# A change to a kernel

A Trainium2 kernel in raw Bass for eight cores. Each change is traced through the code before it is run; then its result is given, and at the end why.

## The inputs

From the reference program:

~~~python
D_MODEL = 1024
BATCH = 16
SEQ = 2048
DEPTH = 1
MOBA_HEADS = 8
MOBA_HEAD_DIM = 64
MOBA_BLOCK = 256
MOBA_TOPK = 3
MOBA_Q_CHUNK = 16
MOBA_WIDTH = MOBA_HEADS * MOBA_HEAD_DIM
DIFF_HEADS = 4
DIFF_HEAD_DIM = 64
DIFF_Q_BLOCK = 128
DIFF_WIDTH = DIFF_HEADS * 2 * DIFF_HEAD_DIM
N_BRANCHES = 2
IN_COLS = 3 * MOBA_WIDTH + 3 * DIFF_WIDTH + N_BRANCHES * D_MODEL
D_FF = -(-8 * D_MODEL // (3 * 256)) * 256
NORM_EPS = 1e-6
SUBLN_EPS = 1e-5
ALIBI_MAX_BIAS = 8.0
NEG = -1e30
def setup_inputs(seed: int = 0) -> dict:
    key = jax.random.key(seed)
    ks = jax.random.split(key, 17)
    L, D = DEPTH, D_MODEL
    def normal(k, shape, scale):
        return jax.random.normal(k, shape, dtype=jnp.float32) * scale
    def gain(k, n):
        return 1.0 + normal(k, (L, n), 0.05)
    return {
        'x': normal(ks[0], (BATCH, SEQ, D), 1.0),
        'norm_mix_pre_g': gain(ks[1], D),
        'w_in': normal(ks[2], (L, D, IN_COLS), D ** -0.5),
        'w_branch_a': normal(ks[3], (L, MOBA_WIDTH, D), MOBA_WIDTH ** -0.5),
        'w_branch_b': normal(ks[4], (L, DIFF_WIDTH, D), DIFF_WIDTH ** -0.5),
        'lam_q1': normal(ks[5], (L, DIFF_HEAD_DIM), 0.1),
        'lam_k1': normal(ks[6], (L, DIFF_HEAD_DIM), 0.1),
        'lam_q2': normal(ks[7], (L, DIFF_HEAD_DIM), 0.1),
        'lam_k2': normal(ks[8], (L, DIFF_HEAD_DIM), 0.1),
        'diff_subln_g': gain(ks[9], 2 * DIFF_HEAD_DIM),
        'w_out': normal(ks[10], (L, D, D), D ** -0.5),
        'norm_mix_post_g': gain(ks[11], D),
        'norm_ffn_pre_g': gain(ks[12], D),
        'w_gate': normal(ks[13], (L, D, D_FF), D ** -0.5),
        'w_up': normal(ks[14], (L, D, D_FF), D ** -0.5),
        'w_down': normal(ks[15], (L, D_FF, D), D_FF ** -0.5),
        'norm_ffn_post_g': gain(ks[16], D),
    }
~~~

## The kernel

This version passes the check below. Parts that the changes do not touch are left out, as marked.

~~~python
import numpy as np
import ml_dtypes
import concourse.bass as bass
import concourse.mybir as mybir
from concourse.bass_utils import run_bass_kernel_spmd
F32 = mybir.dt.float32
BF16 = mybir.dt.bfloat16
AF = mybir.ActivationFunctionType
ALU = mybir.AluOpType
AX = mybir.AxisListType
T = 2048
D = 1024
DFF = 2816
NF = DFF // 128
NFP = NF // 2
NEGM = -30000.0
NPB = 5
MBANK = ((0, 1, 5, 2), (3, 4, 6, 7))
LOWEST = -3.0e38
class Arena:
    def __init__(self, nc, base, top):
        self.nc = nc
        self.ptr = (base + 31) // 32 * 32
        self.top = top
        self.n = 0
    def alloc(self, name, shape, dtype):
        nbytes = 2 if dtype == BF16 else 4
        sz = nbytes
        for s in shape[1:]:
            sz *= s
        off = self.ptr
        self.ptr = (off + sz + 31) // 32 * 32
        assert self.ptr <= self.top, ("SBUF overflow", name, self.ptr, self.top)
        self.n += 1
        return self.nc.alloc_sbuf_tensor_at("%s_%d" % (name, self.n), list(shape), dtype, offset=off)
    def mark(self):
        return self.ptr
    def reset(self, m):
        self.ptr = m
def _alibi_slopes():
    n = 12
    slopes = 2.0 ** (-8.0 * np.arange(1, n + 1) / n)
    diff_idx = np.arange(4) * 3 + 2
    moba_idx = np.setdiff1d(np.arange(n), diff_idx)
    return slopes[moba_idx].astype(np.float32), slopes[diff_idx].astype(np.float32)
# ... lines 46 to 50 left out
    hi = (256 * (pos // 256)).astype(np.float32)
    lo = (pos % 256).astype(np.float32)
# ... lines 53 to 79 left out
def is_diff(g):
    return g % 2 == 0
def head_slot(g):
    return 4 + g // 2 if is_diff(g) else g // 2
class Unit:
    def __init__(self, g, mp, c, n, ch):
        self.g, self.mp, self.c, self.n, self.ch = g, mp, c, n, ch
        self.first, self.last = n == 0, n == c
        self.parts = [(0, 0, 256), (256, 128, 128)] if n == c else [(0, 0, 256), (256, 0, 256)]
        self.width = 384 if n == c else 512
def group_units(g):
    return [Unit(g, mp, c, n, 16 * g + 8 * mp + c) for mp in range(2) for c in range(8) for n in range(c + 1)]
UNITS = [u for g in range(8) for u in group_units(g)]
NU = len(UNITS)
CHUNK_END = [0] * 128
for _i, _u in enumerate(UNITS):
    CHUNK_END[_u.ch] = _i + 1
AHEAD = 2
PARTS = {"q": 4, "k": 4, "v": 8}
SINGLE = ("ks", "gi", "gm", "gr", "mt", "yt", "nt")
EMPTIED_BY_DVE = ("ks", "gi", "gm", "gr", "nt")
def is_pass(step):
    return step[0] in PARTS or step[0] in SINGLE
def pass_key(step):
    return step[:3] if step[0] in PARTS else step
def opens(step):
    return step[0] in SINGLE or (step[0] in PARTS and step[3] == 0)
def closes(step):
    return step[0] in SINGLE or (step[0] in PARTS and step[3] == PARTS[step[0]] - 1)
def proj(kind, g, c):
    return [(kind, g, c, p) for p in range(PARTS[kind])]
def guard(g, a, qts):
    return [("gr", g, a, qt, pc) for qt in qts for pc in range(qt // 4 + 1)]
def spread(steps, lo, hi):
    return [(lo + (hi - lo) * i / len(steps), st) for i, st in enumerate(steps)]
def early_steps():
    slots = [[] for _ in range(32)]
    passes = [proj(kind, 0, c) for c in range(4) for kind in "qk"] + [proj("v", 0, c) for c in range(4)]
    for i, steps in enumerate(passes):
        slots[i if i < 8 else 2 * i - 8] += steps
    for half, lo, hi in ((0, 5, 13), (1, 14, 30)):
        steps = guard(0, 0, range(8 * half, 8 * half + 8))
        for i, st in enumerate(steps):
            slots[lo + (hi - lo) * i // len(steps)].append(st)
        slots[hi].append(("nm", 0, 0, half))
        slots[hi + 1].append(("mt", 0, 0, half))
    return slots
EARLY_SLOTS = early_steps()
EARLY = [st for slot in EARLY_SLOTS for st in slot]
class Pass:
    def __init__(self, eng, bank, prev):
        self.eng, self.bank, self.prev, self.number = eng, bank, prev, 0
def columns(n):
    return 0.0035 + 0.000416 * n
class Schedule:
    SEM, TO_PSUM = 0.10, 0.27
    ACT_LEAD, DVE_LEAD, READY = 0.31, 1.14, 0.02
    PROJ_EARLY, OTHER_EARLY = 11.06, 29.0
    def __init__(self, first):
        self.first = first
        self.order, self.table, self.count = [], {}, {"act": 0, "dve": 0}
        self.pe, self.busy = 0.0, {"act": 0.0, "dve": 0.0, "pool": 0.0}
        self.done = {("nm", -1, 0, 0): 0.0}
        self.free, self.holder = {5: 0.0, 6: 0.0, 7: 0.0}, {5: None, 6: None, 7: None}
        self.later = []
        if not first:
            self.take_early()
    def register(self, step, bank):
        key = pass_key(step)
        eng = "dve" if step[0] in EMPTIED_BY_DVE else "act"
        self.table[key] = Pass(eng, bank, self.holder[bank])
        self.holder[bank] = key
    def number(self, step):
        n = self.table[pass_key(step)]
        self.count[n.eng] += 1
        n.number = self.count[n.eng]
    def take_early(self):
        bank = 7
        for step in EARLY:
            if is_pass(step):
                if opens(step):
                    bank = 13 - bank
                    self.register(step, bank)
                if closes(step):
                    self.number(step)
                    self.done[pass_key(step)] = 0.0
            else:
                self.done[step] = 0.0
        for half in range(2):
            self.done["rows", 0, 0, half] = 0.0
    def needs(self, step):
        kind = step[0]
        if kind == "qk":
            u = UNITS[step[1]]
            out = [("exp", step[1] - 3)] if step[1] >= 3 else []
            return out + ([("rows", u.g, u.mp, u.c // 4)] if u.n == 0 else [])
        if kind == "pv":
            u = UNITS[step[1]]
            out = [("exp", step[1]), ("v", u.g, u.n // 2)]
            return out + ([("fin", u.ch - 2)] if u.first and u.ch >= 2 else [])
        if kind in PARTS:
            _, g, c, part = step
            if part:
                return []
            out = [("qk" if kind != "v" else "pv", 72 * (g - 1) - 1)] if g >= 2 else []
            return out + [("nt", r) for r in range(4 * c, 4 * c + 4) if self.first] + [("wsl", g)]
        if kind == "ks":
            return [("hs", 7)] if self.first else []
        if kind == "gi":
            return [("ks", step[1]), ("q", step[1], step[3]), ("bias", step[1])]
        if kind == "gm":
            return [("gi",) + step[1:]]
# ... lines 192 to 210 left out
    def start(self, step):
        t = self.pe
        for key in self.needs(step):
            if key not in self.done:
                return None
            t = max(t, self.done[key])
        return max(t, min(self.free.values())) if opens(step) else t
    def after(self, eng, t, dur):
        self.busy[eng] = max(self.busy[eng], t) + dur
        return self.busy[eng] + self.SEM
    def bias_rows(self, g):
        done = self.done
        if 2 <= g < 8 and ("mt", g - 1, 0, 1) in done and ("qk", 72 * (g - 1) - 1) in done:
            done["bias", g] = max(done["mt", g - 1, 0, 1], done["qk", 72 * (g - 1) - 1]) + 4.5
    def place(self, step):
        self.order.append(step)
        done, kind, t = self.done, step[0], self.start(step)
# ... lines 228 to 256 left out
        else:
# ... lines 258 to 267 left out
            if closes(step):
                self.number(step)
                dur = {"q": 1.19, "k": 1.19, "v": 0.6, "mt": 0.27, "yt": 0.6, "gr": 0.155 + 0.00105 * width,
                       "ks": 0.3, "nt": 1.03}.get(kind, 0.69)
                end = self.after(n.eng, self.pe + self.TO_PSUM, dur)
                self.free[n.bank] = end
                done[pass_key(step)] = self.after(n.eng, 0.0, 0.55) if kind == "ks" else end
                if kind == "mt":
                    done[("rows",) + step[1:]] = end + 3.6
                    if step[2:] == (0, 1):
                        self.bias_rows(step[1] + 1)
                if kind == "nt":
                    done["read", step[1]] = self.pe
    def queues(self):
        done = self.done
        qs = {name: [] for name in ("nx", "nt", "hs", "proj", "gate", "gr", "yt", "qk", "pv")}
        for g in range(8):
            done["wsl", g] = 0.0
        if self.first:
            qs["nx"] = [(-99, ("nx", r)) for r in range(16)]
            qs["nt"] = [(-99, ("nt", r)) for r in range(16)]
            qs["hs"] = [(2 * n, ("hs", n)) for n in range(8)]
            done["wsl", 0], done["wsl", 1], done["bias", 0], done["bias", 1] = 16.0, 30.0, 28.0, 60.0
            qs["proj"] += [(-8, st) for c in range(4) for kind in "qkv" for st in proj(kind, 0, c)]
        else:
            done["wsl", 1], done["bias", 0], done["bias", 1] = 8.0, 0.0, 4.0
        for g in range(8):
            at = 72 * (g - 1)
            if g >= 1:
                qk = [st for c in range(4) for kind in "qk" for st in proj(kind, g, c)]
                qs["proj"] += spread(qk, at + 0.5, at + 29.85)
                qs["proj"] += spread([st for c in range(4) for st in proj("v", g, c)], at + 29.85, at + 66.71)
            if not is_diff(g):
                qs["gate"].append((at + 3.2, ("ks", g)))
                for a, lag in ((0, 37.3), (1, 41.8)):
                    for i, c in enumerate((2, 3)):
                        qs["gate"] += [(at + lag + 0.9 * i, ("gi", g, a, c)), (at + lag + 2.2 + 0.9 * i, ("gm", g, a, c))]
            for a in range(2):
                if g == 0 and a == 0 and not self.first:
                    continue
                begin = -60 if g == 0 and a == 0 else at + 36.0 if a == 0 else at + 72.1
                for half, lo, hi in ((0, 0.0, 11.0), (1, 11.0, 35.5)):
                    steps = guard(g, a, range(8 * half, 8 * half + 8))
                    qs["gr"] += spread(steps, begin + lo, begin + hi) if begin > -60 else [(-6, st) for st in steps]
                    qs["gr"] += [(begin + hi, ("nm", g, a, half)), (begin + hi + 1.6, ("mt", g, a, half))]
            lag = 6.3 if is_diff(g) else 3.3
            qs["yt"] += [(at + 72 + (36 + (b + 1) * (2 * b + 3) if b < 3 else 72) + lag, ("yt", g, b)) for b in range(4)]
        qs["gate"].sort(key=lambda p: p[0])
        qs["yt"].sort(key=lambda p: p[0])
        qs["yt"].pop()
        qs["qk"] = [(i - AHEAD, ("qk", i)) for i in range(NU)]
        qs["pv"] = [(i, ("pv", i)) for i in range(NU)]
        return qs
    def rank(self, name, step, late):
        if step[0] == "mt":
            return 100
        if name == "nt":
            return 90
        if name == "qk":
            return late + (50 if self.busy["act"] - self.pe < self.ACT_LEAD else 5)
        if name == "gr":
            return late + (35 if self.busy["dve"] - self.pe < self.DVE_LEAD else 3.2)
        return late + 40 if name == "pv" else late + 30 if name in ("gate", "yt") else 0.88 * late + 10
    def beside(self, qs, i):
# ... lines 332 to 334 left out
        if qs["nx"]:
            r = qs["nx"][0][1][1]
            waiting = qs["nt"] and ("hn", qs["nt"][0][1][1]) in self.done
            if (r < 2 or ("nt", r - 2) in self.table) and not (6 + 2.7 * r > self.pe + 3 and waiting):
                self.place(qs["nx"].pop(0)[1])
                moved = True
# ... lines 341 to 350 left out
        qs = self.queues()
# ... lines 352 to 385 left out
SCHEDULES = [Schedule(True).run(), Schedule(False).run()]
# ... lines 387 to 406 left out
def ffn_steps(early):
    return ffn_order(0, False) + ffn_order(1, early)
def row_loads(nseq):
    out = []
    for seq in range(nseq):
        out += [("o", seq, k) for k in range(16)]
        for half in range(2):
            if seq + 1 < nseq:
                out += [("n", seq + 1, 8 * half + k) for k in range(8)]
            out += [("f", seq, 8 * half + k) for k in range(8)]
    return out
def build(nseq=2):
    nc = bass.Bass("TRN2", target_bir_lowering=False)
    def din(name, shape, dt=F32):
        return nc.dram_tensor(name, list(shape), dt, kind="ExternalInput").ap()
# ... lines 422 to 440 left out
    y = nc.dram_tensor("y", [nseq, T, D], F32, kind="ExternalOutput").ap()
    x1s = nc.dram_tensor("x1s", [nseq, T, D], F32).ap()
    w_in_r = w_in.rearrange("(kc p) n -> p kc n", p=128)
    w_in_r4 = w_in.rearrange("(kc p) (a n) -> p kc a n", p=128, n=128)
# ... lines 445 to 451 left out
    ps = nc.alloc_psum_tensor("ps", [128, 8, 512], F32)
# ... lines 453 to 460 left out
    XIN = [ar.alloc("xin", [128, D], F32) for _ in range(3)]
    junk = ar.alloc("junk", [128, D], BF16)
    SSN, SSO, SSH, SSF = ([ar.alloc(nm, [128, 2], F32) for _ in range(4)] for nm in ("ssn", "sso", "ssh", "ssf"))
    TST = [ar.alloc("tst", [128, D], F32) for _ in range(2)]
    GB = ar.alloc("gain_ffn", [128, D], F32)
    norm_mark = ar.mark()
    HN = [ar.alloc("hn", [128, D], BF16) for _ in range(2)]
    GA = ar.alloc("gain_mix", [128, D], F32)
    norm_end = ar.mark()
    ar.reset(norm_mark)
    WSL = [ar.alloc("wsl", [128, 8, 384], BF16)]
# ... lines 472 to 478 left out
    REG = [ar.alloc("reg", [128, 8, T], BF16) for _ in range(2)]
# ... lines 480 to 484 left out
    WGU = [ar.alloc("wgu", [128, 8, 512], BF16) for _ in range(2)]
    sg_mark = ar.mark()
    SG = [ar.alloc("sg", [128, 512], F32) for _ in range(2)]
    ar.reset(wgu_mark)
    QK = [[ar.alloc("qk", [128, T], BF16) for _ in range(4)]]
    assert ar.mark() == sg_mark
    VV = [ar.alloc("vv", [128, 16, 130], BF16)]
# ... lines 492 to 494 left out
    PBF = [ar.alloc("pbf", [128, 512], BF16) for _ in range(NPB)]
# ... lines 496 to 499 left out
    YG = [ar.alloc("yg", [128, 16, 128], BF16) for _ in range(2)]
# ... lines 501 to 504 left out
    ind = [ar.alloc("ind", [65, 512], BF16) for _ in range(4)]
# ... lines 506 to 519 left out
    WM = [ar.alloc("wm", [128, 24, 128], BF16) for _ in range(2)]
    XFIRST = XIN + TST
# ... lines 522 to 526 left out
    HNF = [ar.alloc("hn_first", [128, D], BF16) for _ in range(2)]
    GAF = ar.alloc("gain_first", [128, D], F32)
    ar.reset(work)
    mT = ar.alloc("mT", [128, 8, T], BF16)
    SA = [ar.alloc("sa", [128, 512], F32) for _ in range(2)]
    SB_ = [ar.alloc("sb", [128, 512], F32) for _ in range(2)]
    assert ar.mark() <= merge_end
    TA = [TST[0][:, 512 * i:512 * i + 512] for i in range(2)]
    TB = [TST[1][:, 512 * i:512 * i + 512] for i in range(2)]
    FFN = [ffn_steps(seq + 1 < nseq) for seq in range(nseq)]
    PLAN = [SCHEDULES[min(seq, 1)] for seq in range(nseq)]
    BASE = [{"act": sum(p.count["act"] for p in PLAN[:seq]), "dve": sum(p.count["dve"] for p in PLAN[:seq])}
            for seq in range(nseq + 1)]
    LOADS = row_loads(nseq)
    LOAD = {what: i for i, what in enumerate(LOADS)}
    sem = nc.alloc_semaphore
# ... lines 543 to 555 left out
    s_hn = sem("normed_rows")
    s_tr = sem("transposed")
    s_trc = sem("transposes_copied")
    s_vv1 = sem("ones_beside_v")
    s_wsl = [sem("group_weights_%d" % i) for i in range(2)]
    s_qkx = [sem("bias_rows_%d" % i) for i in range(2)]
    s_pact = sem("passes_done_for_act")
    s_pdve = sem("passes_done_for_dve")
    s_eact = sem("passes_emptied_by_act")
    s_edve = sem("passes_emptied_by_dve")
# ... lines 566 to 569 left out
    s_qk = sem("scores")
# ... lines 571 to 604 left out
    def all_end(e):
        e.drain().then_inc(s_bar, 1)
        e.wait_ge(s_bar, 5)
    def rows_landed(what, seq, k):
        if what == "n" and seq == 0:
            return XFIRST[k], s_xf[k], 16
        i = LOAD[(what, seq, k)]
        return XIN[i % 3], s_x[i % 3], 16 * (i // 3 + 1)
    def rows_loaded(e, what, seq, k):
        rows, sem_, value = rows_landed(what, seq, k)
        e.wait_ge(sem_, value)
        return rows
    def rows_used(e, i):
        what, seq, k = LOADS[i]
        n = 16 * seq + k + 1
        if what == "n":
            e.wait_ge(s_hn, n)
        else:
            e.wait_ge(s_ot if what == "o" else s_pt, 3 * n)
    def stored(e, sems, seq, k):
        e.wait_ge(sems[k % 2], 16 * (8 * seq + k // 2 + 1))
    def pair(n):
        return 2 * (n % 3)
    def pair_reading(seq, n):
        if n < 16:
            return s_ot, 3 * (16 * seq + n) + 2
        half, r = divmod(n - 16, 52)
        if r < 44:
            return s_act, 44 * (2 * seq + half) + r + 1
        return s_pt, 3 * (16 * seq + 8 * half + r - 44) + 2
    def emptied(e, seq, key):
        e.wait_ge(*emptying(seq, key))
    def emptying(seq, key):
        n = PLAN[seq].table[key]
        return (s_eact if n.eng == "act" else s_edve), BASE[seq][n.eng] + n.number
    def made(e, seq, key):
        e.wait_ge(*making(seq, key))
    def making(seq, key):
        n = PLAN[seq].table[key]
        return (s_pact if n.eng == "act" else s_pdve), BASE[seq][n.eng] + n.number
    def down_read(e, seq, t):
        e.wait_ge(s_pt, 3 * (16 * (seq - 1) + t) + 2)
    def transposed(e, sems, seq, k):
        e.wait_ge(sems, 16 * (seq - 1) + k + 1)
    def accumulators(ch):
        return ps[:, 3 + ch % 2, :].rearrange("p (t d) -> p t d", t=2)
    def program_pe(e):
        def norm_transposes(seq, k, bank):
            psb = ps[:, bank, :].bitcast(BF16)
            hn = HNF if seq == 0 else HN
            for kc in range(8):
                ins = e.transpose(out=psb[:, kc * 128:(kc + 1) * 128], in_=hn[k % 2][:, kc * 128:(kc + 1) * 128],
                                  identity=ident[:])
                if kc == 0:
                    ins._wait_ge(s_hn, 16 * seq + k + 1)
            return ins
        def y_transposes(seq, g, b, bank):
            psb = ps[:, bank, :].bitcast(BF16)
            for t in range(4):
                ins = e.transpose(out=psb[:, t * 128:(t + 1) * 128], in_=YG[g % 2][:, 4 * b + t, :], identity=ident[:])
                if t == 0 and is_diff(g):
                    ins._wait_ge(s_dy, 32 * seq + 8 * (g // 2) + 2 * b + 2)
                elif t == 0:
                    ins._wait_ge(s_fin, 128 * seq + 16 * g + 8 + 2 * b + 2)
            return ins
        def out_transposes(seq, k):
            kk = 16 * seq + k
            psb = ps[:, 6 + k % 2, :].bitcast(BF16)
            if k >= 2:
                e.wait_ge(s_ftc, kk - 1)
            for kc in range(8):
                ins = e.transpose(out=psb[:, kc * 128:(kc + 1) * 128], in_=HN[k % 2][:, kc * 128:(kc + 1) * 128],
                                  identity=ident[:])
                if kc == 0:
                    ins._wait_ge(s_fhn, kk + 1)
            ins.then_inc(s_ftr, 1)
        def scores(seq, what):
# ... lines 682 to 689 left out
            for j, (col, q0, nq) in enumerate(u.parts):
# ... lines 691 to 695 left out
                if u.last:
                    ins = e.matmul(ps[:, sb, col:col + 128], lhsT=ident[:], rhs=negtri[:], start=False, stop=True)
            ins.then_inc(s_qk, 1)
        def weighted_sum(seq, what):
            u = UNITS[what]
            us = seq * NU + what
            chs = 128 * seq + u.ch
            pb = PBF[us % NPB]
            acc = accumulators(u.ch)
            v0, w = (0, 129) if is_diff(u.g) else ((0, 65), (65, 65))[u.mp]
            if u.mp == 0 and u.n == u.c and u.c % 2 == 0:
                emptied(e, seq, ("v", u.g, u.c // 2))
            if what == 0:
                e.wait_ge(s_vv1, 12 * seq + 5)
            if what == 72:
                e.wait_ge(s_vv1, 12 * seq + 12)
            if seq >= 1 and u.ch < 2 and u.first:
                down_read(e, seq, 14 + u.ch % 2)
            if u.first and chs >= 2:
                e.wait_ge(s_fin, chs - 1)
            begun = not u.first
            for j, (col, q0, nq) in enumerate(u.parts):
                for t in range(q0 // 128, 2):
                    pc = col + t * 128 - q0
                    ins = e.matmul(acc[:, t, 0:w], lhsT=pb[:, pc:pc + 128],
                                   rhs=VV[u.g % 2][:, 2 * u.n + j, v0:v0 + w], start=not begun,
                                   stop=u.last and j == t, skip_group_check=True)
# ... lines 723 to 726 left out
        def attention_pass(seq, step):
# ... lines 728 to 739 left out
            if kind in ("q", "k"):
                _, _, c, part = step
                if part == 0:
                    if g == 0 and seq == 0:
                        emptied(e, 0, ("nt", 4 * c + 3))
                    elif g == 0:
                        transposed(e, s_trc, seq, 4 * c + 3)
                    if kind == "q" and c == 0:
                        e.wait_ge(s_wsl[p], 48 * (4 * seq + g // 2 + 1))
                w0 = 0 if kind == "q" else 128
                for kc in (2 * part, 2 * part + 1):
                    ins = e.matmul(ps[:, bank, :], lhsT=w[:, kc, w0:w0 + 128], rhs=hT[:, kc, c * 512:(c + 1) * 512],
                                   start=(kc == 0), stop=(kc == 7))
                    if kc == 0 and free:
                        ins._wait_ge(*free)
            elif kind == "v":
                _, _, c, part = step
                i = part // 2
                tt = 4 * c + i
                for kc in range(4 * (part % 2), 4 * (part % 2) + 4):
                    ins = e.matmul(ps[:, bank, i * 128:(i + 1) * 128], lhsT=hT[:, kc, tt * 128:(tt + 1) * 128],
                                   rhs=w[:, kc, 256:384], start=(kc == 0), stop=(kc == 7))
                    if part == 0 and kc == 0 and free:
                        ins._wait_ge(*free)
            elif kind == "ks":
                e.wait_ge(s_wsl[p], 48 * (4 * seq + g // 2 + 1))
                e.wait_ge(s_hs, 10 * (seq + 1))
                for kc in range(8):
                    for h in range(2):
                        ins = e.matmul(ps[:, bank, 0:8], lhsT=w[:, kc, 128:256], rhs=hsx[:, h, kc, :],
                                       start=(kc == 0 and h == 0), stop=(kc == 7 and h == 1))
                        if kc == 0 and h == 0 and free:
                            ins._wait_ge(*free)
            elif kind == "gi":
                _, _, a, c = step
                if g == 1 and a == 0 and c == 2:
                    e.wait_ge(s_vv1, 12 * seq + 12)
                    e.wait_ge(s_ac, 32 * (seq + 1))
                if c == 2:
                    e.wait_ge(s_ks, 8 * seq + 2 * (g // 2) + a + 1)
                if a == 0 and c == 2:
                    e.wait_ge(s_qkx[p], 64 * (4 * seq + g // 2 + 1))
                if a == 0:
                    emptied(e, seq, ("q", g, c))
                ins = e.matmul(ps[0:72, bank, :], lhsT=diffw[a][:, :], rhs=QK[p][a][0:72, c * 512:(c + 1) * 512],
                               start=True, stop=True)
                if free:
                    ins._wait_ge(*free)
            elif kind == "gm":
                _, _, a, c = step
                if free:
                    e.wait_ge(*free)
                for hh in range(2):
                    cs = slice(hh * 256, (hh + 1) * 256)
# ... lines 794 to 797 left out
            elif kind == "gr":
# ... lines 799 to 813 left out
                if free:
                    ins._wait_ge(*free)
                if diagonal:
                    ins = e.matmul(ps[:, bank, k1 - 512 * pc - 128:k1 - 512 * pc], lhsT=negtri[:], rhs=ident[:],
                                   start=False, stop=True)
            elif kind == "yt":
                if free:
                    e.wait_ge(*free)
                ins = y_transposes(seq, g, step[2], bank)
            elif kind == "nt":
                if free:
                    e.wait_ge(*free)
                ins = norm_transposes(seq, step[1], bank)
            else:
                _, _, a, hf = step
                if free:
                    e.wait_ge(*free)
                if g == 0 and a == 0 and hf == 0:
                    e.wait_ge(s_vv1, 12 * seq + 5)
                ins = e.transpose(out=ps[0:80, bank, :].bitcast(BF16)[:, 0:128], in_=nmax[a][:, hf, :],
                                  identity=ident[:])
                ins._wait_ge(s_nm, 3 * (2 * (16 * seq + 2 * g + a) + hf + 1))
            if closes(step):
                ins.then_inc(s_pact if n.eng == "act" else s_pdve, 1)
        e.wait_ge(s_ident, 16)
        for seq in range(nseq):
            hT, yT = REG[seq % 2], REG[1 - seq % 2]
            for step in PLAN[seq].order:
# ... lines 842 to 845 left out
                elif is_pass(step):
                    attention_pass(seq, step)
            e.wait_ge(s_exp, NU * (seq + 1))
            e.wait_ge(s_eact, BASE[seq + 1]["act"])
            e.wait_ge(s_edve, BASE[seq + 1]["dve"])
            for step in range(33):
                if step < 32:
# ... lines 853 to 946 left out
    def row_scale(e, src, k, ring, s_done, s_source, value):
        ss = ring[k % 4]
        ins = e.activation(out=junk[:], in_=src, func=AF.Square, accum_out=ss[:, 0:1])
        ins._wait_ge(s_source, value)
        ins.then_inc(s_done, 1)
        ins = e.activation(out=ss[:, 1:2], in_=ss[:, 0:1], func=AF.Ln, scale=1.0 / D, bias=epsD[:, 0:1])
        ins._wait_ge(s_done, 3 * k + 1)
        ins.then_inc(s_done, 1)
        ins = e.activation(out=ss[:, 1:2], in_=ss[:, 1:2], func=AF.Exp, scale=-0.5)
        ins._wait_ge(s_done, 3 * k + 2)
        ins.then_inc(s_done, 1)
    def program_act(e):
        e.wait_ge(s_cset, 3)
        def norm_scale(seq, k):
            kk = 16 * seq + k
            if kk >= 4:
                e.wait_ge(s_hn, kk - 3)
            rows, s_rows, landed = rows_landed("n", seq, k)
            row_scale(e, rows[:], kk, SSN, s_rs, s_rows, landed)
        def norm_copy(seq, k, bank):
            ins = e.activation(out=REG[seq % 2][:, :, k * 128:(k + 1) * 128],
                               in_=ps[:, bank, :].bitcast(BF16).rearrange("p (k t) -> p k t", k=8), func=AF.Copy)
            ins._wait_ge(s_tr, 16 * (seq - 1) + k + 1)
            ins.then_inc(s_trc, 1)
        def y_copy(seq, g, b, bank):
            return e.activation(out=REG[1 - seq % 2][:, head_slot(g), b * 512:(b + 1) * 512],
                                in_=ps[:, bank, :].bitcast(BF16)[:, 0:512], func=AF.Copy)
        def out_rows_scale(seq, k):
            kk = 16 * seq + k
            row_scale(e, TST[k % 2][:], kk, SSH, s_frs, s_ot, 3 * kk + 3)
        def out_copy(seq, k):
            ins = e.activation(out=REG[seq % 2][:, :, k * 128:(k + 1) * 128],
                               in_=ps[:, 6 + k % 2, :].bitcast(BF16).rearrange("p (k t) -> p k t", k=8), func=AF.Copy)
            ins._wait_ge(s_ftr, 16 * seq + k + 1)
            ins.then_inc(s_ftc, 1)
# ... lines 982 to 1009 left out
        for seq in range(nseq):
            for step in PLAN[seq].order:
# ... lines 1012 to 1017 left out
                elif kind == "qk":
# ... lines 1019 to 1022 left out
                    ins = e.activation(out=PBF[us % NPB][:, 0:w], in_=ps[:, us % 3, 0:w], func=AF.Exp)
                    ins._wait_ge(s_qk, us + 1)
                    ins.then_inc(s_exp, 1)
                elif kind == "fb":
# ... lines 1027 to 1031 left out
                    for t in range(2):
                        ins = e.activation(out=dSQ[:, t, :], in_=dY[:, 2 * c + t, :], func=AF.Square,
                                           accum_out=dSS[f % 2][:, t:t + 1])
                        if t == 0:
                            ins._wait_ge(s_fin, 128 * seq + ch + 1)
                        ins.then_inc(s_dq, 1)
                    ins = e.activation(out=dRS[f % 4][:], in_=dSS[f % 2][:], func=AF.Ln, scale=1.0 / 128,
# ... lines 1039 to 1096 left out
    def rows_out(e, src_banks, ss, gain, resid, k, s_done, s_scaled):
        tst = TST[k % 2]
        for hf in range(2):
            ins = e.scalar_tensor_tensor(out=tst[:, hf * 512:(hf + 1) * 512], in0=ps[:, src_banks + hf, :],
                                         scalar=ss[:, 1:2], in1=gain[:, hf * 512:(hf + 1) * 512],
                                         op0=ALU.mult, op1=ALU.mult)
            if hf == 0:
                ins._wait_ge(s_scaled, 3 * k + 3)
            ins.then_inc(s_done, 1)
        ins = e.tensor_tensor(out=tst[:], in0=tst[:], in1=resid, op=ALU.add)
        ins._wait_ge(s_done, 3 * k + 2)
        ins.then_inc(s_done, 1)
    def program_dve(e):
# ... lines 1110 to 1112 left out
        def first_constants():
            for sl in range(2):
                e.memset(pmax[sl][:], LOWEST).then_inc(s_vv1, 1)
                e.memset(nmax[sl][:], 0.0).then_inc(s_vv1, 1)
            e.memset(VV[0][:, :, 0:130:129], 1.0).then_inc(s_vv1, 1)
        def second_constants():
            e.memset(VV[1][:, :, 0:130:129], 1.0).then_inc(s_vv1, 1)
            for sl in range(2):
                e.memset(diffw[sl][:], 0.0).then_inc(s_vv1, 1)
            for i in range(4):
                e.memset(ind[i][64:65, :], 1.0).then_inc(s_vv1, 1)
        def norm_rows(seq, k):
            kk = 16 * seq + k
            if seq == 0:
                x_k, gain, hn = XFIRST[k], GAF, HNF[k % 2]
            else:
                x_k, gain, hn = XIN[LOAD[("n", seq, k)] % 3], GA, HN[k % 2]
            if k == 0:
                e.wait_ge(s_ga, 16 * (2 * seq + 1))
            if k >= 2 and seq == 0:
                made(e, 0, ("nt", k - 2))
            elif k >= 2:
                transposed(e, s_tr, seq, k - 2)
            elif seq > 0:
                e.wait_ge(s_ftr, 16 * seq - 1 + k)
            ins = e.scalar_tensor_tensor(out=hn[:], in0=x_k[:], scalar=SSN[kk % 4][:, 1:2], in1=gain[:],
                                         op0=ALU.mult, op1=ALU.mult)
            ins._wait_ge(s_rs, 3 * kk + 3)
            ins.then_inc(s_hn, 1)
# ... lines 1142 to 1154 left out
        def out_rows_norm(seq, k):
            kk = 16 * seq + k
            if k == 0:
                e.wait_ge(s_gb, 16 * (2 * seq + 1))
            if k >= 2:
                e.wait_ge(s_ftr, kk - 1)
            ins = e.scalar_tensor_tensor(out=HN[k % 2][:], in0=TST[k % 2][:], scalar=SSH[kk % 4][:, 1:2], in1=GB[:],
                                         op0=ALU.mult, op1=ALU.mult)
            ins._wait_ge(s_frs, 3 * kk + 3)
            ins.then_inc(s_fhn, 1)
        def negated_maxima(seq, step):
            _, g, a, b = step
            m = 2 * (16 * seq + 2 * g + a) + b
            rm = rmax[a][:, 8 * b:8 * b + 8]
            ins = e.tensor_reduce(out=rm, in_=pmax[a][:, 8 * b:8 * b + 8, :], axis=AX.X, op=ALU.max)
            ins._wait_ge(*emptying(seq, ("gr", g, a, 8 * b + 7, 2 * b + 1)))
            ins.then_inc(s_nm, 1)
            ins = e.tensor_scalar(out=nmax[a][:, b, 0:8], in0=rm, scalar1=-1.0, scalar2=None, op0=ALU.mult)
            ins._wait_ge(s_nm, 3 * m + 1)
            ins.then_inc(s_nm, 1)
            ins = e.scalar_tensor_tensor(out=nmax[a][:, b, 8:16], in0=rm, scalar=-1.0, in1=nmax[a][:, b, 0:8],
                                         op0=ALU.mult, op1=ALU.subtract)
            ins._wait_ge(s_nm, 3 * m + 2)
            ins.then_inc(s_nm, 1)
        def empty_pass(seq, step):
# ... lines 1180 to 1211 left out
            else:
# ... lines 1213 to 1217 left out
                ins.then_inc(s_edve, 1)
        def finish_chunk(seq, ch):
            g, mp, c = ch // 16, (ch % 16) // 8, ch % 8
            chs = 128 * seq + ch
# ... lines 1222 to 1226 left out
            ins = e.reciprocal(out=r[:], in_=acc[:, :, lc])
            ins._wait_ge(s_pv, seq * NU + CHUNK_END[ch])
            ins.then_inc(s_rl, 1)
            if not is_diff(g):
# ... lines 1231 to 1242 left out
            else:
# ... lines 1244 to 1253 left out
                ins._wait_ge(s_dl, f + 1)
                e.scalar_tensor_tensor(out=dY[:, 2 * c + 1, :], in0=acc[:, 1, 1:129],
                                       scalar=rlam[c % 2][:, 1:2], in1=dY[:, 2 * c + 1, :],
                                       op0=ALU.mult, op1=ALU.add).then_inc(s_fin, 1)
        first_constants()
        for seq in range(nseq):
            second_constants()
            e.wait_ge(s_vv1, 12 * (seq + 1))
            for step in PLAN[seq].order:
                kind = step[0]
                if kind == "nx":
# ... lines 1265 to 1311 left out
            for entry in FFN[seq]:
# ... lines 1313 to 1319 left out
                elif kind == "es":
                    e.wait_ge(s_gu, 176 * (seq + 1))
                    e.wait_ge(s_act, 88 * (seq + 1))
                    e.wait_ge(s_hn, 16 * (seq + 2))
                    first_constants()
                    e.wait_ge(s_vv1, 12 * (seq + 1) + 5)
                elif kind == "early" and what[0] == "nm":
                    negated_maxima(seq + 1, what)
                elif kind == "early" and is_pass(what):
# ... lines 1329 to 1353 left out
                e.wait_ge(s_dn, 16 * (seq + 1))
        all_end(e)
    def program_pool(e):
        def group_weights(g):
            a0 = 12 + g // 2 if is_diff(g) else g // 2
            for i3 in range(3):
                e.dma_start(out=WSL[g % 2][:, :, i3 * 128:(i3 + 1) * 128],
                            in_=w_in_r4[:, :, a0 + 4 * i3, :]).then_inc(s_wsl[g % 2], 16)
        def next_weights(seq, g):
            made(e, seq, ("v", g - 2, 3))
            if not is_diff(g):
                made(e, seq, ("ks", g - 2))
            group_weights(g)
        def merge_weights(j):
            wm, js = WM[j % 2], 128 * j
            e.dma_start(out=wm[:, 0:4, :], in_=w_a_r[:, :, js:js + 128]).then_inc(s_wm[j % 2], 16)
            e.dma_start(out=wm[:, 4:8, :], in_=w_b_r[:, :, js:js + 128]).then_inc(s_wm[j % 2], 16)
            e.dma_start(out=wm[:, 8:16, :], in_=w_in_r[:, :, 3072 + js:3072 + js + 128]).then_inc(s_wm[j % 2], 16)
            e.dma_start(out=wm[:, 16:24, :], in_=w_in_r[:, :, 4096 + js:4096 + js + 128]).then_inc(s_wm[j % 2], 16)
        def gate_up_weights(fp):
            w = WGU[fp % 2]
            e.dma_start(out=w[:, :, 0:256], in_=w_gate_r[:, :, 256 * fp:256 * fp + 256]).then_inc(s_wgu[fp % 2], 16)
            e.dma_start(out=w[:, :, 256:512], in_=w_up_r[:, :, 256 * fp:256 * fp + 256]).then_inc(s_wgu[fp % 2], 16)
        def diff_outputs(seq, g):
            if g >= 2:
                made(e, seq, ("yt", g - 2, 3))
            for c in range(8):
                f = 32 * seq + 8 * (g // 2) + c
                ins = e.tensor_tensor(out=dYG[c % 2][:], in0=dY[:, 2 * c:2 * c + 2, :],
                                      in1=gsub[:].unsqueeze(1).to_broadcast([128, 2, 128]), op=ALU.mult)
                ins._wait_ge(s_fin, 128 * seq + 16 * g + 8 + c + 1)
                ins.then_inc(s_dg, 1)
                e.wait_ge(s_dg, f + 1)
                ins = e.tensor_tensor(out=YG[g % 2][:, 2 * c:2 * c + 2, :], in0=dYG[c % 2][:],
                                      in1=dRS[f % 4][:].unsqueeze(2).to_broadcast([128, 2, 128]), op=ALU.mult)
                ins._wait_ge(s_drs, 2 * f + 2)
                ins.then_inc(s_dy, 1)
        group_weights(0)
        e.wait_ge(s_hn, 8)
        for seq in range(nseq):
            e.wait_ge(s_dn, 16 * seq)
            group_weights(1)
            next_weights(seq, 2)
            e.wait_ge(s_ac, 32 * (seq + 1))
            diff_outputs(seq, 0)
# ... lines 1399 to 1409 left out
            diff_outputs(seq, 6)
            e.wait_ge(s_pv, seq * NU + 504)
            gate_up_weights(0)
            gate_up_weights(1)
# ... lines 1414 to 1426 left out
            if seq + 1 < nseq:
                e.wait_ge(s_hn, 16 * (seq + 2))
                e.wait_ge(s_tr, 16 * (seq + 1))
                group_weights(0)
        all_end(e)
    def program_sp(e):
        def bias_rows(seq, g):
            hA, hB = (8 + g // 2, 8 + g // 2) if is_diff(g) else (g - 1, g)
            q = QK[g % 2]
            if g >= 2:
                e.wait_ge(s_qk, seq * NU + 72 * (g - 1))
            for i, src in enumerate((c_qx[hA], c_qx[hB])):
                e.dma_start(out=q[i][64:80, :], in_=src).then_inc(s_qkx[g % 2], 16)
            for i, src in enumerate((c_kx[hA], c_kx[hB])):
                e.dma_start(out=q[2 + i][64:82, :], in_=src).then_inc(s_qkx[g % 2], 16)
        def max_rows(seq, g, a, hf):
            emptied(e, seq, ("mt", g, a, hf))
            for r in range(2):
                e.dma_start(out=QK[g % 2][a][80 + r:81 + r, hf * 1024:(hf + 1) * 1024].rearrange("o (t p) -> o t p", p=128),
                            in_=mrow[a][hf][8 * r:8 * r + 8, :]).then_inc(s_md[g % 2][a][hf], 16)
        def first_rows(k):
            e.dma_start(out=XFIRST[k][:], in_=x[0, k * 128:(k + 1) * 128, :]).then_inc(s_xf[k], 16)
        def load_rows(what, seq, k):
            i = LOAD[(what, seq, k)]
            if i >= 3:
                rows_used(e, i - 3)
            else:
                e.wait_ge(s_hn, 16)
            if what == "f":
                stored(e, s_os, seq, k)
            src = x1s if what == "f" else x
            e.dma_start(out=XIN[i % 3][:], in_=src[seq, k * 128:(k + 1) * 128, :]).then_inc(s_x[i % 3], 16)
        first_rows(0)
        e.dma_start(out=GAF[:], in_=g_pre.partition_broadcast(128)).then_inc(s_ga, 16)
        e.dma_start(out=ident[:], in_=c_ident).then_inc(s_ident, 16)
        for k in range(1, 6):
            first_rows(k)
        e.dma_start(out=negtri[:], in_=c_negtri).then_inc(s_negtri, 16)
        bias_rows(0, 0)
        for k in range(6, 16):
            first_rows(k)
        e.dma_start(out=lamt[:], in_=lamv.partition_broadcast(128)).then_inc(s_lamt, 16)
        for seq in range(nseq):
# ... lines 1470 to 1531 left out
def GU_USE(seq, half, fp):
    per = (6, 5)[fp % 2]
    return per * (2 * seq + half) + fp // 2 + 1
# ... lines 1535 to 1558 left out
~~~

## The check

Each version is built for the chip and then run in the instruction-level simulator with its race detector on. The run must end, and the outputs must be finite and agree with the reference within bounds. A version can fail by a data race, a semaphore race, a deadlock, NaN or inf, wrong values, a read of memory that it has not written, or a refusal by the build. The simulator fills memory that was never written with NaN and refuses most reads of bytes that still belong to an earlier tile.

## Change 1, to the kernel above

~~~diff
--- before.py
+++ after.py
@@ -133,10 +133,13 @@
     return 0.0035 + 0.000416 * n
 class Schedule:
     SEM, TO_PSUM = 0.10, 0.27
-    ACT_LEAD, DVE_LEAD, READY = 0.31, 1.14, 0.02
-    PROJ_EARLY, OTHER_EARLY = 11.06, 29.0
+    PLACES = {True: (0.317, 1.56, 0.012, 23.136, 39.177, -0.179, 30.398, 63.033, 36.0, 71.935, 6.738, 31.512, 36.597, 40.001),
+              False: (0.273, 1.341, 0.009, 26.821, 41.385, 3.672, 38.37, 56.447, 42.332, 66.575, 6.894, 22.702, 39.679, 12.361)}
     def __init__(self, first):
         self.first = first
+        (self.ACT_LEAD, self.DVE_LEAD, self.READY, self.PROJ_EARLY, self.OTHER_EARLY, self.QK_FROM, self.QK_TO, self.V_TO,
+         guard_a, guard_b, self.GUARD_HALF, self.GUARD_SPAN, mask_a, mask_b) = self.PLACES[first]
+        self.GUARD_FROM, self.MASK_LAG = (guard_a, guard_b), (mask_a, mask_b)
         self.order, self.table, self.count = [], {}, {"act": 0, "dve": 0}
         self.pe, self.busy = 0.0, {"act": 0.0, "dve": 0.0, "pool": 0.0}
         self.done = {("nm", -1, 0, 0): 0.0}
@@ -144,6 +147,9 @@
         self.later = []
         if not first:
             self.take_early()
+            self.busy["act"], self.busy["dve"], self.free[5] = 2.0, 5.1, 3.5
+            done = self.done
+            done["acc", 0], done["acc", 1] = 0.0, 3.5
     def register(self, step, bank):
         key = pass_key(step)
         eng = "dve" if step[0] in EMPTIED_BY_DVE else "act"
@@ -176,6 +182,8 @@
         if kind == "pv":
             u = UNITS[step[1]]
             out = [("exp", step[1]), ("v", u.g, u.n // 2)]
+            if u.first and u.ch < 2 and not self.first:
+                out.append(("acc", u.ch))
             return out + ([("fin", u.ch - 2)] if u.first and u.ch >= 2 else [])
         if kind in PARTS:
             _, g, c, part = step
@@ -273,7 +281,7 @@
                 self.free[n.bank] = end
                 done[pass_key(step)] = self.after(n.eng, 0.0, 0.55) if kind == "ks" else end
                 if kind == "mt":
-                    done[("rows",) + step[1:]] = end + 3.6
+                    done[("rows",) + step[1:]] = end + 3.9
                     if step[2:] == (0, 1):
                         self.bias_rows(step[1] + 1)
                 if kind == "nt":
@@ -287,7 +295,7 @@
             qs["nx"] = [(-99, ("nx", r)) for r in range(16)]
             qs["nt"] = [(-99, ("nt", r)) for r in range(16)]
             qs["hs"] = [(2 * n, ("hs", n)) for n in range(8)]
-            done["wsl", 0], done["wsl", 1], done["bias", 0], done["bias", 1] = 16.0, 30.0, 28.0, 60.0
+            done["wsl", 0], done["wsl", 1], done["bias", 0], done["bias", 1] = 22.0, 60.0, 24.0, 60.0
             qs["proj"] += [(-8, st) for c in range(4) for kind in "qkv" for st in proj(kind, 0, c)]
         else:
             done["wsl", 1], done["bias", 0], done["bias", 1] = 8.0, 0.0, 4.0
@@ -295,18 +303,18 @@
             at = 72 * (g - 1)
             if g >= 1:
                 qk = [st for c in range(4) for kind in "qk" for st in proj(kind, g, c)]
-                qs["proj"] += spread(qk, at + 0.5, at + 29.85)
-                qs["proj"] += spread([st for c in range(4) for st in proj("v", g, c)], at + 29.85, at + 66.71)
+                qs["proj"] += spread(qk, at + self.QK_FROM, at + self.QK_TO)
+                qs["proj"] += spread([st for c in range(4) for st in proj("v", g, c)], at + self.QK_TO, at + self.V_TO)
             if not is_diff(g):
                 qs["gate"].append((at + 3.2, ("ks", g)))
-                for a, lag in ((0, 37.3), (1, 41.8)):
+                for a, lag in enumerate(self.MASK_LAG):
                     for i, c in enumerate((2, 3)):
                         qs["gate"] += [(at + lag + 0.9 * i, ("gi", g, a, c)), (at + lag + 2.2 + 0.9 * i, ("gm", g, a, c))]
             for a in range(2):
                 if g == 0 and a == 0 and not self.first:
                     continue
-                begin = -60 if g == 0 and a == 0 else at + 36.0 if a == 0 else at + 72.1
-                for half, lo, hi in ((0, 0.0, 11.0), (1, 11.0, 35.5)):
+                begin = -60 if g == 0 and a == 0 else at + self.GUARD_FROM[a]
+                for half, lo, hi in ((0, 0.0, self.GUARD_HALF), (1, self.GUARD_HALF, self.GUARD_SPAN)):
                     steps = guard(g, a, range(8 * half, 8 * half + 8))
                     qs["gr"] += spread(steps, begin + lo, begin + hi) if begin > -60 else [(-6, st) for st in steps]
                     qs["gr"] += [(begin + hi, ("nm", g, a, half)), (begin + hi + 1.6, ("mt", g, a, half))]
@@ -556,7 +564,9 @@
     s_hn = sem("normed_rows")
     s_tr = sem("transposed")
     s_trc = sem("transposes_copied")
+    s_ind = sem("indicator_ones")
     s_vv1 = sem("ones_beside_v")
+    s_wf = [sem("first_weights_%d" % i) for i in range(3)]
     s_wsl = [sem("group_weights_%d" % i) for i in range(2)]
     s_qkx = [sem("bias_rows_%d" % i) for i in range(2)]
     s_pact = sem("passes_done_for_act")
@@ -646,6 +656,8 @@
         e.wait_ge(s_pt, 3 * (16 * (seq - 1) + t) + 2)
     def transposed(e, sems, seq, k):
         e.wait_ge(sems, 16 * (seq - 1) + k + 1)
+    def weights_landed(e, seq, g):
+        e.wait_ge(s_wsl[g % 2], 48 * (4 * seq + g // 2 + g % 2))
     def accumulators(ch):
         return ps[:, 3 + ch % 2, :].rearrange("p (t d) -> p t d", t=2)
     def program_pe(e):
@@ -706,9 +718,9 @@
             if u.mp == 0 and u.n == u.c and u.c % 2 == 0:
                 emptied(e, seq, ("v", u.g, u.c // 2))
             if what == 0:
-                e.wait_ge(s_vv1, 12 * seq + 5)
+                e.wait_ge(s_vv1, 8 * seq + 5)
             if what == 72:
-                e.wait_ge(s_vv1, 12 * seq + 12)
+                e.wait_ge(s_vv1, 8 * seq + 8)
             if seq >= 1 and u.ch < 2 and u.first:
                 down_read(e, seq, 14 + u.ch % 2)
             if u.first and chs >= 2:
@@ -744,8 +756,10 @@
                         emptied(e, 0, ("nt", 4 * c + 3))
                     elif g == 0:
                         transposed(e, s_trc, seq, 4 * c + 3)
-                    if kind == "q" and c == 0:
-                        e.wait_ge(s_wsl[p], 48 * (4 * seq + g // 2 + 1))
+                    if c == 0 and seq == 0 and g == 0:
+                        e.wait_ge(s_wf["qk".index(kind)], 16)
+                    elif kind == "q" and c == 0:
+                        weights_landed(e, seq, g)
                 w0 = 0 if kind == "q" else 128
                 for kc in (2 * part, 2 * part + 1):
                     ins = e.matmul(ps[:, bank, :], lhsT=w[:, kc, w0:w0 + 128], rhs=hT[:, kc, c * 512:(c + 1) * 512],
@@ -754,6 +768,8 @@
                         ins._wait_ge(*free)
             elif kind == "v":
                 _, _, c, part = step
+                if c == 0 and part == 0 and seq == 0 and g == 0:
+                    e.wait_ge(s_wf[2], 16)
                 i = part // 2
                 tt = 4 * c + i
                 for kc in range(4 * (part % 2), 4 * (part % 2) + 4):
@@ -762,7 +778,7 @@
                     if part == 0 and kc == 0 and free:
                         ins._wait_ge(*free)
             elif kind == "ks":
-                e.wait_ge(s_wsl[p], 48 * (4 * seq + g // 2 + 1))
+                weights_landed(e, seq, g)
                 e.wait_ge(s_hs, 10 * (seq + 1))
                 for kc in range(8):
                     for h in range(2):
@@ -773,7 +789,8 @@
             elif kind == "gi":
                 _, _, a, c = step
                 if g == 1 and a == 0 and c == 2:
-                    e.wait_ge(s_vv1, 12 * seq + 12)
+                    e.wait_ge(s_vv1, 8 * seq + 8)
+                    e.wait_ge(s_ind, 4 * (seq + 1))
                     e.wait_ge(s_ac, 32 * (seq + 1))
                 if c == 2:
                     e.wait_ge(s_ks, 8 * seq + 2 * (g // 2) + a + 1)
@@ -829,7 +846,7 @@
                 if free:
                     e.wait_ge(*free)
                 if g == 0 and a == 0 and hf == 0:
-                    e.wait_ge(s_vv1, 12 * seq + 5)
+                    e.wait_ge(s_vv1, 8 * seq + 5)
                 ins = e.transpose(out=ps[0:80, bank, :].bitcast(BF16)[:, 0:128], in_=nmax[a][:, hf, :],
                                   identity=ident[:])
                 ins._wait_ge(s_nm, 3 * (2 * (16 * seq + 2 * g + a) + hf + 1))
@@ -1119,8 +1136,6 @@
             e.memset(VV[1][:, :, 0:130:129], 1.0).then_inc(s_vv1, 1)
             for sl in range(2):
                 e.memset(diffw[sl][:], 0.0).then_inc(s_vv1, 1)
-            for i in range(4):
-                e.memset(ind[i][64:65, :], 1.0).then_inc(s_vv1, 1)
         def norm_rows(seq, k):
             kk = 16 * seq + k
             if seq == 0:
@@ -1258,7 +1273,7 @@
         first_constants()
         for seq in range(nseq):
             second_constants()
-            e.wait_ge(s_vv1, 12 * (seq + 1))
+            e.wait_ge(s_vv1, 8 * (seq + 1))
             for step in PLAN[seq].order:
                 kind = step[0]
                 if kind == "nx":
@@ -1322,7 +1337,7 @@
                     e.wait_ge(s_act, 88 * (seq + 1))
                     e.wait_ge(s_hn, 16 * (seq + 2))
                     first_constants()
-                    e.wait_ge(s_vv1, 12 * (seq + 1) + 5)
+                    e.wait_ge(s_vv1, 8 * (seq + 1) + 5)
                 elif kind == "early" and what[0] == "nm":
                     negated_maxima(seq + 1, what)
                 elif kind == "early" and is_pass(what):
@@ -1354,16 +1369,17 @@
                 e.wait_ge(s_dn, 16 * (seq + 1))
         all_end(e)
     def program_pool(e):
-        def group_weights(g):
+        def group_weights(g, s_w):
             a0 = 12 + g // 2 if is_diff(g) else g // 2
             for i3 in range(3):
                 e.dma_start(out=WSL[g % 2][:, :, i3 * 128:(i3 + 1) * 128],
-                            in_=w_in_r4[:, :, a0 + 4 * i3, :]).then_inc(s_wsl[g % 2], 16)
+                            in_=w_in_r4[:, :, a0 + 4 * i3, :]).then_inc(s_w[i3], 16)
         def next_weights(seq, g):
             made(e, seq, ("v", g - 2, 3))
             if not is_diff(g):
                 made(e, seq, ("ks", g - 2))
-            group_weights(g)
+            e.wait_ge(s_qk, seq * NU + 72 * (g - 2) + 16)
+            group_weights(g, [s_wsl[g % 2]] * 3)
         def merge_weights(j):
             wm, js = WM[j % 2], 128 * j
             e.dma_start(out=wm[:, 0:4, :], in_=w_a_r[:, :, js:js + 128]).then_inc(s_wm[j % 2], 16)
@@ -1388,11 +1404,14 @@
                                       in1=dRS[f % 4][:].unsqueeze(2).to_broadcast([128, 2, 128]), op=ALU.mult)
                 ins._wait_ge(s_drs, 2 * f + 2)
                 ins.then_inc(s_dy, 1)
-        group_weights(0)
+        group_weights(0, s_wf)
         e.wait_ge(s_hn, 8)
         for seq in range(nseq):
             e.wait_ge(s_dn, 16 * seq)
-            group_weights(1)
+            group_weights(1, [s_wsl[1]] * 3)
+            for i in range(4):
+                e.memset(ind[i][64:65, :], 1.0).then_inc(s_ind, 1)
+            e.wait_ge(s_ind, 4 * (seq + 1))
             next_weights(seq, 2)
             e.wait_ge(s_ac, 32 * (seq + 1))
             diff_outputs(seq, 0)
@@ -1427,7 +1446,7 @@
             if seq + 1 < nseq:
                 e.wait_ge(s_hn, 16 * (seq + 2))
                 e.wait_ge(s_tr, 16 * (seq + 1))
-                group_weights(0)
+                group_weights(0, [s_wsl[0]] * 3)
         all_end(e)
     def program_sp(e):
         def bias_rows(seq, g):
@@ -1459,11 +1478,13 @@
         first_rows(0)
         e.dma_start(out=GAF[:], in_=g_pre.partition_broadcast(128)).then_inc(s_ga, 16)
         e.dma_start(out=ident[:], in_=c_ident).then_inc(s_ident, 16)
-        for k in range(1, 6):
+        for k in range(1, 5):
             first_rows(k)
         e.dma_start(out=negtri[:], in_=c_negtri).then_inc(s_negtri, 16)
         bias_rows(0, 0)
-        for k in range(6, 16):
+        for k in range(5, 16):
+            if k in (5, 7, 9):
+                e.wait_ge(s_wf[(k - 5) // 2], 16)
             first_rows(k)
         e.dma_start(out=lamt[:], in_=lamv.partition_broadcast(128)).then_inc(s_lamt, 16)
         for seq in range(nseq):
~~~

### Trace

1. Hunks in order.
- `Schedule`: per-sequence tuples in `PLACES`, setting the leads and the target positions of projections, guards (`gr`) and masks (`gi`, `gm`).
- `__init__`: starting busy times for the second schedule; `done["acc", 0/1]`.
- `needs`: `pv` gains `("acc", u.ch)`.
- `place`/`queues`: new `rows` and `wsl` estimates; spreads take the tuple; `for a, lag in enumerate(self.MASK_LAG)`.
- New semaphores `s_ind` and `s_wf[3]`; `weights_landed` recounts `s_wsl`.
- PE: `s_vv1` waits go from 12 to 8 per sequence; group 0 of sequence 0 waits on `s_wf`; `gi` gains an `s_ind` wait.
- DVE: four `ind` memsets leave `second_constants`.
- Pool: `group_weights(g, s_w)`, an `s_qk` wait in `next_weights`, four `ind` memsets.
- SP: row loads 5, 7 and 9 wait on `s_wf`.

2. `s_vv1`. `first_constants` makes 2*2 + 1 = 5 increments. `second_constants` now makes 1 + 2 = 3. The totals run 5, 8, then 13 (in `es`) and 16. The waits are 8*seq + 5 = 5, 13 and 8*seq + 8 = 8, 16; the DVE waits for 8, 16 and, in `es`, 13. All agree.

3. `s_wsl`. Group 0 of sequence 0 now counts on `s_wf`, so `s_wsl[0]` gets groups 2, 4, 6 (48, 96, 144) and then group 0 of sequence 1 (192). `weights_landed(e, 0, 2)` asks for 48*1; `(1, 0)` asks for 48*4 = 192; `(1, 2)` asks for 240. Odd side: `(0, 1)` asks for 48*(0+0+1) = 48 and `(1, 1)` for 48*5 = 240, the fifth load. Counts match.

4. `s_wf`. Each slice has its own semaphore, raised by 16 by one DMA. q c=0 waits on index 0, k c=0 on index 1, v c=0 part 0 on index 2. The projection queue of sequence 0 is built in the order c, then `"qkv"`, so each kind's first use is its c=0 pass. The Trainium skill's DMA page says that only the full 16 means that all the data landed, and 16 is what is asked. Closed.

5. SP. Does `e.wait_ge(s_wf[(k - 5) // 2], 16)` close a cycle? Pool issues `group_weights(0, s_wf)` as its first act, before `e.wait_ge(s_hn, 8)`, so nothing on SP is needed for it. k = 5, 7, 9 give indices 0, 1, 2. No cycle.

6. Pool's `e.wait_ge(s_qk, seq * NU + 72 * (g - 2) + 16)`. For g=2 this is unit 16 of the sequence. PE needs group 2's weights only in projections that `needs` holds behind `("qk", 71)`. For g=3 the value is 88; `ks` of group 3 targets 144 + 3.2, less an `OTHER_EARLY` near 41, so about 106. The order of later `next_weights` and `diff_outputs` calls is partly left out (1399-1409); the printed start shows no cycle.

7. `ind` memset on Pool: SBUF, one partition, bf16, a plain memset, which the skill lists among GpSimd's operations. Pool holds it behind `s_dn` 16*seq, as the DVE was held at the end of the previous sequence. Pool then waits for `s_ind` itself. What matters is PE's side.

8. PE reads `ind` in `gm` (the four lines are left out, but the sole printed guard for these tiles sits in `gi`):
`if g == 1 and a == 0 and c == 2:` then `s_vv1`, `e.wait_ge(s_ind, 4 * (seq + 1))`, `e.wait_ge(s_ac, 32 * (seq + 1))`. Likewise `if a == 0 and c == 2:` waits on `s_qkx`, and `if a == 0:` waits for the emptied q. So each of these guards rests on a=0 being issued before a=1. Does the new schedule keep that?

9. Gate queue for g=1, at = 0.
- First sequence: `mask_a, mask_b` = 36.597, 40.001. The gi targets are a=0 at 36.6 and 37.5, a=1 at 40.0 and 40.9. a=0 leads.
- Second sequence: 39.679, 12.361. Targets: `ks` 3.2; a=1 gi c=2 at 12.361, gi c=3 at 13.261, gm at 14.561 and 15.461; a=0 gi at 39.679 and 40.579, gm at 41.879 and 42.779.

`qs["gate"].sort(key=lambda p: p[0])` then puts all four a=1 entries ahead of the first a=0 entry. Before the change the lags were 37.3 and 41.8, so a=0 led.

10. Does `needs` restore the order? `gi` needs `ks`, `("q", g, c)` and `("bias", g)`; `gm` needs its own `gi` by `step[1:]`, which includes a. Nothing ties a=1 to a=0. `run` is left out; the other queues are taken from the head, as in `qs["nx"].pop(0)`, and the sorted queue has a=1 at its head.

11. What does `gi(1, 1, 2)` of sequence 1 wait for? c == 2 gives `s_ks` >= 8 + 0 + 1 + 1 = 10, plus the bank's `free`. `s_ks` comes from the DVE after its own `s_vv1` wait, so `diffw` is covered. `s_qkx[1]` >= 64*5 = 320 for rows 64:72 of `QK[1][1]` is not waited for here; an earlier wait in `gr` or `scores` cannot be seen. The q wait is also skipped, and `free` might cover that one.

12. `s_ind` can be judged more firmly: it is new, so no unchanged line can wait on it, and its only PE wait is under a == 0. Could Pool's memset of sequence 1 be ordered before `gm(1, 1, 2)` through another signal? After its memsets Pool next signals through `s_wsl[0]` for group 2 (used by PE after unit 71) and through `s_dg` and `s_dy` of `diff_outputs(1, 0)`, which need `s_fin` of chunk 8, whose first unit is 36. The group 1 weights are issued before the memsets, so `s_wsl[1]` orders nothing about them.

13. When is `gm(1, 1, 2)` placed? It follows gi c=3, which needs q(1, 3). The q/k spread is 3.672 to 38.37 over 32 steps; q(1, 3) is steps 24 to 27, targets about 29.7 to 32.9, and may run up to 26.8 early. `yt(0, 0)`, PE's first wait on `s_dy`, targets 36 + 3 + 6.3 = 45.3 and needs the finish of chunks 8 and 9. So `gm` comes first, with no printed path from Pool's memset of `ind[i][64:65, :]` to PE's read.

14. The memset runs early, so the values may happen to be right, but the accesses are unordered. The same skipped line drops `s_ac`, which Pool and PE both wait for before using constants; what it loads is left out. The sequence 0 order, with a=0 first, shows none of this.

15. Weighing: the semaphore counts and the weight loads close. The fault is the reversed mask order in the second schedule, which leaves the `ind` write on Pool, and probably the `s_qkx` rows and the q rows, unordered with PE's reads. A data race is the forecast; the remaining doubt is an ordering in the unseen schedule loop. Wrong values would come only after it.

Verdict before the run: it fails with a data race (chance of passing: 12 in 100).

### Result

The version failed with a data race.

~~~text
RaceCondition: Single-core race (core 0)
READ(ind_80_122) without proper synchronization with prior op WRITE(ind_80_122) which is Pool instruction #194, but this READ is only synchronized with Pool instructions through #106.
Prior Instruction I-1072 :  PL Memset out=[dt.bfloat16@ind_80_122_set+32768:[[512, 1], [1, 512]]] mode=Const constant=16256  update:S[indicator_ones]++1
Current Instruction I-12359 :  PE Matmult wait:S[passes_emptied_by_dve]>=776 out=[dt.float32@ps_set+3584:[[4096, 72], [1, 256]]] in=[dt.bfloat16@ind_80_122_set:[[512, 65], [1, 256]], dt.bfloat16@pairsum_72_114_set+288:[[576, 65], [1, 72]]] start_tensor_calc=True stop_tensor_calc=True tile_size=(128, 128) tile_position=(0, 0) 
~~~

## Trying a fix

Steps 9 to 13 found it: the reader of `ind_80_122` fits an a=1 `gm`; Pool #194 is its `indicator_ones` memset, beyond #106. Where a=1 leads, its first `gi` should make the waits itself. Swapping mask targets would undo tuning, so the a conditions go, on `s_qkx` and q too.

~~~diff
--- before.py
+++ after.py
@@ -789,5 +789,5 @@
             elif kind == "gi":
                 _, _, a, c = step
-                if g == 1 and a == 0 and c == 2:
+                if g == 1 and c == 2:
                     e.wait_ge(s_vv1, 8 * seq + 8)
                     e.wait_ge(s_ind, 4 * (seq + 1))
@@ -795,8 +795,7 @@
                 if c == 2:
                     e.wait_ge(s_ks, 8 * seq + 2 * (g // 2) + a + 1)
-                if a == 0 and c == 2:
+                if c == 2:
                     e.wait_ge(s_qkx[p], 64 * (4 * seq + g // 2 + 1))
-                if a == 0:
-                    emptied(e, seq, ("q", g, c))
+                emptied(e, seq, ("q", g, c))
                 ins = e.matmul(ps[0:72, bank, :], lhsT=diffw[a][:, :], rhs=QK[p][a][0:72, c * 512:(c + 1) * 512],
                                start=True, stop=True)
~~~

Within each a, c=2 leads, so `s_ind` >= 4 * (seq + 1) now precedes every group 1 `gm`, and `s_qkx` and the emptied q precede every `gi`. `needs` already places `gi` after q and bias, so those waits should not deadlock. The new risk is `s_ac`, now awaited near target 12.361: its load is left out and could sit behind a later PE pass. Another ordering by a in left-out lines could also show. Chance of passing: 77 in 100.

The patched version passed the check.

The pass confirms that waits independent of a cure the `ind` race and that the early `s_ac` wait does not deadlock here; the patched version was not run on a chip. The new `s_qkx` and q waits were not tested alone, so their need is not proven. For the second a they repeat waits already met. The patch gives up the freedom of the a=1 `gi` passes, and of the PE work queued behind them, to start before those signals; the tuned targets stay.

## Why change 1 failed

The deciding rule, that engines order only through semaphores, comes from the Trainium skill's architecture page, so a chip is exposed too; the memset stands near the start of Pool's work for the sequence, so a stale read there is possible, not shown (not run). Before the change the lags 37.3 and 41.8 put a=0, with the `s_vv1` wait that covered the DVE's `ind` memsets, ahead of a=1. The move to Pool is the other half: the DVE waits for `s_vv1` before the passes of its own loop over `PLAN[seq].order`, so a PE wait for one of those passes would also have ordered memsets made by the DVE, but the one that this `gm` waits for does not order Pool's `ind` memset.

The trace in hindsight. The forecast was right. Steps 9 and 12 decided it and hold. The recounts hold: `s_wsl` 192 and 240, `s_vv1` 5, 8, 13, 16, `yt(0, 0)` at 45.3, `s_ks` 10, `s_qkx` 320. Steps 8, 10 and 13 leaned on left-out lines: the `gm` reads and `run`'s head-first order. Step 11's claim that `s_ks` covers `diffw` rested on unseen lines. The result settles the doubt about an unseen ordering of `ind`. The patched version waits for the `s_qkx` rows and q rows of step 11 regardless of a.

To carry over. When a change re-times a schedule so that passes can swap places, check every wait placed under a condition such as `a == 0` that assumes which pass is issued first, especially a wait for a write just moved to another engine.
